# A change to a kernel

A Trainium2 kernel in raw Bass. Each change is traced through the code before it is run; then its result is given, and at the end why.

## The inputs

From the reference program:

~~~python
D_MODEL = 1024
BATCH = 1
SEQ = 256
DEPTH = 2
CHUNK = 64
MIX_WIDTH = D_MODEL
N_MIXERS = 4
GROUP_WIDTH = MIX_WIDTH // N_MIXERS
POOL_WINDOWS = (2, 4, 8, 16)
POOL_GROUP = GROUP_WIDTH // len(POOL_WINDOWS)
SGU_HEADS = 4
SGU_BLOCK = 128
SGU_HEAD_DIM = GROUP_WIDTH // SGU_HEADS
LRU_BLOCKS = 4
LRU_BLOCK_DIM = GROUP_WIDTH // LRU_BLOCKS
CONV_WIDTH = 4
LRU_C = 8.0
HGRN_HEADS = 4
HGRN_HEAD_DIM = GROUP_WIDTH // HGRN_HEADS
N_IN_SLICES = 9
IN_WIDTH = N_IN_SLICES * GROUP_WIDTH
D_FF = 7 * D_MODEL // 2
N_EXPERTS = 8
TOP_K = 2
N_DENSE = (DEPTH + 1) // 2
N_MOE = DEPTH // 2
EPS = 1e-6
MIN_FORGET = 1e-30
kernel_name = 'hybrid_stream_block'
~~~

The reference program's inputs, by name, type and shape:

~~~text
x: float32 [1, 256, 1024]
c: float32 [1, 1024]
w_mod: float32 [2, 1024, 6144]
b_mod: float32 [2, 6144]
norm_mix: float32 [2, 1024]
norm_ffn: float32 [2, 1024]
norm_final: float32 [1024]
w_in: float32 [2, 1024, 2304]
w_out: float32 [2, 1024, 1024]
pool_w: float32 [2, 4, 64, 64]
pool_scale: float32 [2, 256]
pool_out_norm: float32 [2, 256]
sgu_ws: float32 [2, 4, 128, 128]
sgu_b: float32 [2, 4, 128]
sgu_out_norm: float32 [2, 256]
conv_w: float32 [2, 4, 256]
conv_b: float32 [2, 256]
lru_wa: float32 [2, 4, 64, 64]
lru_ba: float32 [2, 256]
lru_wx: float32 [2, 4, 64, 64]
lru_bx: float32 [2, 256]
lru_lambda: float32 [2, 256]
lru_out_norm: float32 [2, 256]
hgrn_gamma: float32 [2, 256]
hgrn_out_norm: float32 [2, 256]
ffn_w1: float32 [1, 1024, 3584]
ffn_w3: float32 [1, 1024, 3584]
ffn_w2: float32 [1, 3584, 1024]
router_w: float32 [1, 1024, 8]
router_b: float32 [1, 8]
moe_w1: float32 [1, 8, 1024, 3584]
moe_w3: float32 [1, 8, 1024, 3584]
moe_w2: float32 [1, 8, 3584, 1024]
~~~

## The kernel

This version passes the check below. Parts that the changes do not touch are left out, as marked.

~~~python
from contextlib import ExitStack
import concourse.bass as bass
from concourse import mybir
P = 128
D = 1024
KB = D // P
T = 256
TT = T // P
DEPTH = 2
G = 256
CB = G // P
HD = 64
# ... lines 13 to 17 left out
W = 512
NJ = DFF // W
HB = W // P
NE = 8
SLOTS = P
EPS = 1e-6
MIN_FORGET = 1e-30
C = 16
# ... lines 26 to 35 left out
X = mybir.AxisListType.X
# ... lines 37 to 55 left out
HIGHS = 3
assert UNITS % HIGHS == 0
QUARTERS = [u for j in range(NJ + 1) for u in
# ... lines 59 to 68 left out
MOE_ORDER = []
for _J in range(len(GROUPS_OF)):
    MOE_ORDER += _ups(_J)
    if _J:
# ... lines 73 to 79 stand in the diff
    def __init__(self, sem, names):
        self.sem, self.names = sem, names
        self.count = 0
        self.index = {n: i + 1 for i, n in enumerate(names)}
    def at(self, name, rep=0):
        return rep * len(self.names) + self.index[name]
    def said(self, name):
# ... lines 87 to 92 stand in the diff
N_CONSTS = 81
CHAIN = CB * (NC - 1)
STEPS = {
# ... lines 96 to 150 left out
        ("q").split(),
# ... lines 152 to 163 stand in the diff
        ("c").split(),
    "slot_v":
        ("pos none").split(),
# ... lines 167 to 173 left out
        ("s0 s1 spread ah0 ah1 s2 s3 ah2 ah3 s4 s5 ah4 ah5 s6 ah6").split(),
# ... lines 175 to 195 stand in the diff
    with ctx:
        def sb(name, shape, dt=F32):
            return ctx.enter_context(nc.sbuf_tensor(name, shape, dt))
        def sem(name):
            return ctx.enter_context(nc.semaphore(name))
# ... lines 201 to 208 left out
        xn = sb("xn", [P, TT, D])
# ... lines 210 to 212 left out
        gate_row = sb("gate_row", [P, D])
        consts = sb("consts", [P, 7, P])
        ident, ones, head_ones, triu, lower, before, iota_f = (consts[:, i, :] for i in range(7))
# ... lines 216 to 219 left out
        eps_col = sb("eps_col", [P, 1])
        params = sb("params", [P, DEPTH, NROWS])
        c_row = sb("c_row", [KB, P])
        c_act = sb("c_act", [P, KB])
        lru_k = sb("lru_k", [P, DEPTH, 2, CB])
        floor_col = sb("floor_col", [P, DEPTH, 3, CB])
# ... lines 226 to 231 stand in the diff
        shared.enter_context(nc.sbuf_tensor("mod_acc_place", [P, 2, D], F32R))
# ... lines 233 to 235 left out
        h_t = low.enter_context(nc.sbuf_tensor("h_t", [P, KB, T], F32))
# ... lines 237 to 242 left out
        band_b = low.enter_context(nc.sbuf_tensor("band_b", [P, NH, P], F32))
# ... lines 244 to 247 left out
        prow = tmp[0:NROWS, 0, 0:DEPTH * P].rearrange("p (l n) -> p l n", l=DEPTH)
        low.close()
# ... lines 250 to 256 stand in the diff
        dispatch = mb("dispatch", [P, 2, TT, SLOTS])
# ... lines 258 to 264 stand in the diff
        act_low = mb("act_low", [P, 2, W], F32R)
        y_high = mb("y_high", [P, D], F32R)
# ... lines 267 to 274 stand in the diff
        bank = [ctx.enter_context(nc.psum_tensor(f"bank{i}", [P, W], F32)) for i in range(8)]
# ... lines 276 to 279 left out
        s_blk = sem("blocks_loaded")
        s_ws = sem("ws_loaded")
        s_gate = sem("gate_bias_loaded")
        s_router = sem("router_loaded")
        high_made = sem("high_made")
        low_made = sem("low_made")
        unit_used = sem("unit_used")
        s_const = sem("constants_made")
        s_out = sem("out_stored")
        s_early = sem("first_half_landed")
        def steps(name):
            return Steps(sem(name), STEPS[name])
# ... lines 292 to 298 left out
        res_v = steps("res_v")
# ... lines 300 to 302 left out
        route_v, route_a, route_t = steps("route_v"), steps("route_a"), steps("route_t")
        disp_v, choice_v = steps("disp_v"), steps("choice_v")
        slot_v, slot_a, gather_t = steps("slot_v"), steps("slot_a"), steps("gather_t")
# ... lines 306 to 312 stand in the diff
        def mark(ins, s, name):
            s.said(name)
# ... lines 315 to 329 left out
        def mod_summed(l, n, half=1):
# ... lines 331 to 374 left out
        def moe_low(u, i):
            return ring_low[:, (NPRE + u * NCH + i) % RING, :]
# ... lines 377 to 380 left out
        def unit_at(r, m):
            return r * UNITS + m + 1
        def used_at(r, m):
            return r * UNITS + m + 1
        def quarter(tensor, u):
            kind, j, hb = u
# ... lines 387 to 390 left out
        def quarter_high(m):
            t = tmp_r[:, 6 + 2 * (m % HIGHS):8 + 2 * (m % HIGHS), :].rearrange("p a n -> p (a n)")
            if QUARTERS[m][0] == "w2":
                return t.rearrange("p (o n) -> p o n", o=1)
# ... lines 395 to 402 stand in the diff
            return q == 0 and g * PAIR + u == 0
        def is_last(q, g, u):
            return q == 0 and g * PAIR + u == NE - 1
        block = ctx.enter_context(nc.Block())
        @block.sync
        def _(eng):
# ... lines 409 to 423 left out
            def load_pass(q):
                for c in range(NE * NCH):
# ... lines 426 to 438 left out
                    else:
                        cols = len(GROUPS_OF[j]) * W
                        k = KB * W // cols
# ... lines 442 to 455 stand in the diff
                for k, w in enumerate((a["pool_w"], a["lru_wa"], a["lru_wx"])):
# ... lines 457 to 510 left out
            pos = band_b[:, 0, 0:1]
            made(eng.memset(band_a[:, :, :], 1.0))
            for g, win in enumerate(WINDOWS):
# ... lines 514 to 517 left out
                for m, n in ((band_a[:, g, :], EDGE), (band_b[:, g, :], P)):
                    made(eng.affine_select(out=m, in_=m, compare_op=ALU.is_ge, fill=0.0, base=0,
                                           pattern=[[1, n]], channel_multiplier=-1))
                    made(eng.affine_select(out=m, in_=m, compare_op=ALU.is_ge, fill=0.0, base=win - 1,
# ... lines 522 to 527 stand in the diff
            load_blocks(1)
            eng.wait_ge(mix_v.sem, mix_v.at("yd1", 0))
            load_mask(1)
            eng.wait_ge(res_v.sem, res_v.at("r7", 1))
# ... lines 532 to 541 stand in the diff
            mm = nc.tensor.matmul
            def row_sum_columns(l, part):
                n = MOD_PARTS.index(part)
# ... lines 545 to 580 left out
            def h_made(q, k):
                s, name = {0: (norm_a, "h1"), 2: (norm_v, "h3"), 4: (norm_a, "h5"), 6: (norm_v, "h7")}[k]
                eng.wait_ge(s.sem, s.at(name, q))
# ... lines 584 to 742 left out
            def ffn():
                for m, (kind, j, hb) in enumerate(QUARTERS):
# ... lines 745 to 765 left out
                    else:
# ... lines 767 to 774 left out
                        for tt in range(TT):
                            for half in range(2):
                                o, c, t = bank[4 + 2 * tt + half][:, :], slice(half * W, (half + 1) * W), slice(tt * P, (tt + 1) * P)
                                mm(o, high[:, t], w_h[:, 0, c], start=j == 0 and hb == 0, stop=False)
                                mm(o, high[:, t], w_l[:, 0, c], start=False, stop=False)
                                ins = mm(o, low_[:, t], w_h[:, 0, c], start=False, stop=j == NJ - 1 and hb == HB - 1)
# ... lines 781 to 801 stand in the diff
                for k in range(4):
# ... lines 803 to 821 left out
            def one_expert(q, g, u):
                r = expert(q, g, u)
                old = combined(q, r)
                def three(out_, x_h, x_l, w_h, w_l, first, last):
                    mm(out_, x_h, w_h, start=first, stop=False)
                    mm(out_, x_h, w_l, start=False, stop=False)
                    return mm(out_, x_l, w_h, start=False, stop=last)
# ... lines 829 to 834 left out
                            eng.wait_ge(fill_v.sem, fill_v.at("lb" if half else "la", r))
# ... lines 836 to 854 left out
                def down(j):
                    i = MOE_ORDER.index(("w2", j, 0))
                    eng.wait_ge(moe_v.sem, moe_v.at(f"al{j}", r))
                    w_l = moe_low(u, i).rearrange("p (b n) -> p b n", n=D)
                    for part in range(2):
                        m = 2 * i + part
                        w_h = w_high[:, m % HIGHS, :].rearrange("p (b n) -> p b n", n=D)
                        eng.wait_ge(low_made, unit_at(r, m))
                        for half in range(2):
                            c = slice(half * W, (half + 1) * W)
                            for bb in range(HB // 2):
                                hb = part * HB // 2 + bb
                                h = slice(hb * P, (hb + 1) * P)
                                ins = three(bank[4 + half][:, :], act_high[:, j % 2, h], act_low[:, j % 2, h],
# ... lines 869 to 874 stand in the diff
                else:
# ... lines 876 to 882 stand in the diff
                eng.wait_ge(moe_a.sem, moe_a.at("s1", r))
                up(1, "w1", 0)
                turn(0)
                eng.wait_ge(moe_a.sem, moe_a.at("spread", r))
# ... lines 887 to 893 stand in the diff
# ... lines 894 to 914 left out
                up(3, "w1", 0)
                up(3, "w3", 2)
# ... lines 917 to 932 stand in the diff
# ... lines 933 to 944 left out
                    mark(ins.then_inc(pre_t.sem, 1), pre_t, "rows")
# ... lines 946 to 960 left out
        def _(eng):
# ... lines 962 to 997 left out
                    done(eng, tt_(mod_tmp[:, :], b, bias, ALU.add).then_inc(mod_e.sem, 1), mod_e, "add", rep)
# ... lines 999 to 1005 left out
            def gate(l, which, b):
                rep = 2 * l + which
                eng.wait_ge(s_gate, 16 * (rep + 1))
                eng.wait_ge(gate_t.sem, gate_t.at("sum", rep))
                for half in range(2):
                    g = gate_row[:, half * W:(half + 1) * W]
                    done(eng, tt_(g, b[half][:, :], g, ALU.add).then_inc(gate_v.sem, 1), gate_v, f"g{half}", rep)
# ... lines 1013 to 1019 left out
            def norm_h(q):
                for b in (1, 3):
                    eng.wait_ge(norm_t.sem, norm_t.at(f"t{b}", q))
                    for i in range(2):
                        k = 2 * b + i
                        done(eng, ts_(h_t[:, k, :], bank[4 + b][:, i * T:(i + 1) * T],
# ... lines 1026 to 1032 stand in the diff
                        eng.wait_ge(s.sem, s.at(name, last))
                    c = slice(half * W, (half + 1) * W)
                    done(eng, tt_(t, src[n], gate_row[:, c], ALU.mult).then_inc(res_v.sem, 1),
                         res_v, f"r{2 * n}", rep)
                    done(eng, tt_(x[:, tt, c], x[:, tt, c], t, ALU.add).then_inc(res_v.sem, 1),
                         res_v, f"r{2 * n + 1}", rep)
# ... lines 1039 to 1136 left out
                eng.wait_ge(mix_a.sem, mix_a.at("a1", l))
                v(tt_(t(11), t(10), t(10), ALU.mult).then_inc(mix_v.sem, 1), "a2")
# ... lines 1139 to 1144 left out
                v(tt_(t(9), t(11), t(9), ALU.mult).then_inc(mix_v.sem, 1), "bb")
# ... lines 1146 to 1244 left out
            def at_low(j):
                eng.wait_ge(part_a.sem, part_a.at(f"a{j}"))
                a0 = 2 + 2 * (j % 2)
# ... lines 1248 to 1263 stand in the diff
                    done_(tt_(eq, src, wide_(m), ALU.is_equal).then_inc(route_v.sem, 1), f"eq{n}")
                    done_(stt(out=cand, in0=eq, scalar=-100.0, in1=ids, op0=ALU.mult, op1=ALU.add).then_inc(route_v.sem, 1),
                          f"cand{n}")
                    done_(nc.vector.tensor_reduce(f1, cand, X, ALU.min).then_inc(route_v.sem, 1), f"first{n}")
# ... lines 1268 to 1271 left out
                done_(tt_(sel, sel1, sel2, ALU.add).then_inc(route_v.sem, 1), "sel")
                done_(tt_(d, m2, m1, ALU.subtract).then_inc(route_v.sem, 1), "diff")
                done_(nc.vector.tensor_copy(chosen[:, 1, 0:NE, :].rearrange("p e t -> p t e"), sel).then_inc(route_v.sem, 1),
                      "ch1")
                eng.wait_ge(route_t.sem, route_t.at("pos"))
# ... lines 1277 to 1281 left out
                done_(ts_(r, er, 1.0, None, ALU.add).then_inc(route_v.sem, 1), "one")
                done_(nc.vector.reciprocal(r, r).then_inc(route_v.sem, 1), "w1")
                done_(tt_(er, er, r, ALU.mult).then_inc(route_v.sem, 1), "w2")
                done_(tt_(w, sel1, wide_(r), ALU.mult).then_inc(route_v.sem, 1), "sw1")
                done_(tt_(wt, sel2, wide_(er), ALU.mult).then_inc(route_v.sem, 1), "sw2")
                done_(tt_(wt, wt, w, ALU.add).then_inc(route_v.sem, 1), "wt")
# ... lines 1288 to 1301 stand in the diff
                    done(eng, ts_(dispatch[:, u, tt, :], iota_f, chosen[:, 0, e, tt:tt + 1],
                                  chosen[:, 1, e, tt:tt + 1], ALU.is_equal, ALU.mult).then_inc(disp_v.sem, 1),
                         disp_v, f"d{tt}", rep)
            def dispatch_again(e, u, rep):
# ... lines 1306 to 1308 left out
                for tt in range(TT):
                    done(eng, ts_(dispatch[:, u, tt, :], iota_f, choice[:, u, 0, tt:tt + 1],
                                  choice[:, u, 1, tt:tt + 1], ALU.is_equal, ALU.mult).then_inc(disp_v.sem, 1),
                         disp_v, f"d{tt}", rep)
            def low(r, u, m):
                c = slice(m % 2 * (KB * W // 2), (m % 2 + 1) * (KB * W // 2))
# ... lines 1315 to 1337 stand in the diff
                    old = combined(q, r)
                    first, last = is_first(q, g, u), is_last(q, g, u)
                    old_weight = choice[:, (u + 1) % 2, 2, :] if q else chosen[:, 2, r - 1, :] if r else None
                    def product(j):
                        eng.wait_ge(moe_a.sem, moe_a.at(f"s{j}", r))
                        eng.wait_ge(unit_used, used_at(r, last_unit("w3", j // 2)))
                        done(eng, tt_(act_m[:, j % 2, :], act_s[:, j % 2, :], bank[2 + j % 2][:, :], ALU.mult).then_inc(moe_v.sem, 1),
                             moe_v, f"m{j}", r)
                    def act_lows(j):
                        eng.wait_ge(moe_a.sem, moe_a.at(f"ah{j}", r))
# ... lines 1348 to 1361 stand in the diff
                            if q:
# ... lines 1363 to 1369 left out
                            product(m - 16)
# ... lines 1371 to 1382 stand in the diff
                        if m == 37:
# ... lines 1384 to 1386 left out
            def experts(q):
                if q:
                    done(eng, ts_(chosen[:, 0, 0:NE, :], chosen[:, 0, 0:NE, :], float(-SLOTS), None, ALU.add).then_inc(slot_v.sem, 1),
                         slot_v, "pos")
# ... lines 1391 to 1396 stand in the diff
                    fill_low(part, q * NE, 0)
# ... lines 1398 to 1400 left out
                else:
# ... lines 1402 to 1409 stand in the diff
            mod_part(0, 1)
            eng.wait_ge(pre_t.sem, pre_t.at("rows"))
# ... lines 1412 to 1435 left out
            pv(tt_(e1, e0, e1, ALU.add).then_inc(pre_v.sem, 1), "c1")
# ... lines 1437 to 1447 left out
            for l in range(DEPTH):
# ... lines 1449 to 1460 left out
                if l == 0:
# ... lines 1462 to 1484 stand in the diff
                        eng.wait_ge(res_v.sem, res_v.at(f"r{4 * tt + 3}", after))
                    done(eng, act(unused, x[:, tt, :], ACT.Square, accum_out=norm_s[:, 0, tt:tt + 1]).then_inc(s.sem, 1),
                         s, f"sq{tt}", rep)
                    done(eng, act(norm_s[:, 1, tt:tt + 1], norm_s[:, 0, tt:tt + 1], ACT.Sqrt, bias=eps_col[:, 0:1],
                                  scale=1.0 / D).then_inc(s.sem, 1), s, f"rt{tt}", rep)
            def norm(q):
# ... lines 1491 to 1493 left out
                for b in (0, 2):
                    eng.wait_ge(norm_t.sem, norm_t.at(f"t{b}", q))
                    for i in range(2):
                        k = 2 * b + i
                        done(eng, act(h_t[:, k, :], bank[4 + b][:, i * T:(i + 1) * T], ACT.Identity,
                                      bias=mod_col[:, 2 * q, k:k + 1], scale=mod_col[:, 2 * q + 1, k:k + 1]).then_inc(norm_a.sem, 1),
# ... lines 1500 to 1513 left out
                eng.wait_ge(mix_v.sem, mix_v.at("b1", l))
# ... lines 1515 to 1625 left out
            def at_highs(j):
                eng.wait_ge(ffn_v.sem, ffn_v.at("a1", j))
                if j >= 2:
                    eng.wait_ge(ffn_u.sem, ffn_u.at("q", QUARTER["w2", j - 2, 3]))
# ... lines 1630 to 1646 stand in the diff
                if m % 2 == 0:
                    moe_arrived(eng, q, g, u, m // 2)
                if q or r or m >= HIGHS:
                    eng.wait_ge(unit_used, used_at(r, m - HIGHS))
                c = slice(m % 2 * (KB * W // 2), (m % 2 + 1) * (KB * W // 2))
# ... lines 1652 to 1658 stand in the diff
                    r = expert(q, g, u)
                    old = combined(q, r)
                    first, last = is_first(q, g, u), is_last(q, g, u)
# ... lines 1662 to 1665 left out
                    def gated(j):
# ... lines 1667 to 1669 left out
                        done(eng, act(act_s[:, j % 2, :], bank[j % 2][:, :], ACT.Silu).then_inc(moe_a.sem, 1),
                             moe_a, f"s{j}", r)
                    for m in range(UNITS):
# ... lines 1673 to 1679 stand in the diff
                        if m == 10:
                            eng.wait_ge(moe_t.sem, moe_t.at("spread", r))
                            done(eng, act(spread[:, :], bank[7][:, 0:T], ACT.Copy).then_inc(moe_a.sem, 1),
# ... lines 1683 to 1688 left out
                        if m == 22:
                            act_highs(2)
# ... lines 1691 to 1700 stand in the diff
                        if m == 36:
# ... lines 1702 to 1704 left out
            def experts(q):
                if q:
                    eng.wait_ge(disp_v.sem, disp_v.at("d1", NE))
# ... lines 1708 to 1722 stand in the diff
                     pre_a, "gexp")
                done(eng, act(small[:, 6, 0:DEPTH * CB], small[:, 1, 0:DEPTH * CB], ACT.Exp, scale=-1.0).then_inc(pre_a.sem, 1),
# ... lines 1725 to 1770 left out
            eng.wait_ge(gate_t.sem, gate_t.at("sum", 2 * DEPTH - 1))
            for m in range(HIGHS):
                high(0, 0, 0, m)
# ... lines 1774 to 1783 stand in the diff
        'router_b', 'moe_w1', 'moe_w3', 'moe_w2']
_OUTS = [((1, T, D), 'float32')]
# ... lines 1786 to 1800 left out
~~~

## The check

Each version is built for the chip and then run in the instruction-level simulator with its race detector on. The run must end, and the outputs must be finite and agree with the reference within bounds. A version can fail by a data race, a semaphore race, a deadlock, NaN or inf, wrong values, a read of memory that it has not written, or a refusal by the build. The simulator fills memory that was never written with NaN and refuses most reads of bytes that still belong to an earlier tile.

## Change 1, to the kernel above

~~~diff
--- before.py
+++ after.py
@@ -73,7 +73,7 @@
         MOE_ORDER += [("w2", j, 0) for j in GROUPS_OF[_J - 1]]
 MOE_ORDER += [("w2", j, 0) for j in GROUPS_OF[-1]]
 assert len(MOE_ORDER) == NCH
-COMBINE_BANKS = (6, 7, 4, 5)
+COMBINE = ((0, 0, 6), (1, 0, 4), (0, 1, 7), (1, 1, 5))
 def last_unit(kind, J):
     return max(2 * i + 1 for i, c in enumerate(MOE_ORDER) if c[:2] == (kind, J))
 class Steps:
@@ -87,6 +87,7 @@
         assert self.names[self.count % len(self.names)] == name, (self.names[self.count % len(self.names)], name)
         self.count += 1
 N_ROW_LOADS = 17
+STORES = 3
 FIRST_CONSTS = 10
 DVE_K = 6
 MIX_CONSTS = 22
@@ -152,12 +153,12 @@
     "ffn_u":
         ("q").split(),
     "route_v":
-        ("lg max0 eq0 cand0 first0 pick0 lg2 max1 eq1 cand1 first1 pick1 sel diff ch1 ch0 one w1 w2 sw1 sw2 wt ch2 "
+        ("lgt lg max0 eq0 cand0 first0 pick0 lg2 max1 eq1 cand1 first1 pick1 sel diff ch1 ch0 one w1 w2 sw1 sw2 wt ch2 "
          "most most_i idle").split(),
     "route_a":
         ("exp").split(),
     "route_t":
-        ("logits pos most").split(),
+        ("rows logits pos most").split(),
     "disp_v":
         ("d0 d1").split(),
     "choice_v":
@@ -175,21 +176,23 @@
     "moe_t":
         ("spread t0 t1 t2 t3 t4 t5 t6").split(),
     "comb_v":
-        ("yl0 yl1").split(),
+        ("yg0 yg1 yl0 yl1").split(),
     "comb_a":
         ("yh0 yh1").split(),
     "comb_t":
-        ("c0 c1 c2 c3").split(),
+        ("c00 c10 c01 c11").split(),
     "fill_v":
         ("la lb").split(),
     "fill_a":
         ("x0 x1 x2 x3 h0 x4 x5 x6 x7 h1").split(),
     "sum_v":
-        ("a0 a1 a2 a3").split(),
+        ("a00 a10 a01 a11").split(),
+    "half_t":
+        ("y").split(),
     "end_v":
-        ("rc0 out0 rc1 out1").split(),
+        ("rc0 o00 o01 rc1 o10 o11").split(),
     "end_a":
-        ("sq0 rt0 sq1 rt1").split(),
+        ("table sq00 b0 sq10 b1 sq01 rt0 sq11 rt1").split(),
 }
 def hybrid_stream_block(nc, a, out):
     ctx = ExitStack()
@@ -226,6 +229,8 @@
         small = sb("small", [P, 16, 8])
         sgu_bias = sb("sgu_bias", [NH, P])
         norm_s = sb("norm_s", [P, 4, TT])
+        router = sb("router", [P, KB, NE])
+        router_bias = sb("router_bias", [NE, 1])
         low = ExitStack()
         shared = ExitStack()
         h_low = shared.enter_context(nc.sbuf_tensor("h_low", [P, KB, T], F32R))
@@ -250,7 +255,7 @@
         moe_mem = ExitStack()
         def mb(name, shape, dt=F32):
             return moe_mem.enter_context(nc.sbuf_tensor(name, shape, dt))
-        x_slots = mb("x_slots", [P, 4, SLOTS])
+        x_slots = mb("x_slots", [P, KB, SLOTS])
         x_high = mb("x_high", [P, 2, KB, SLOTS], F32R)
         w_high = mb("w_high", [P, HIGHS, KB * W // 2], F32R)
         x_low = mb("x_low", [P, 2, KB, SLOTS], F32R)
@@ -258,7 +263,7 @@
         choice = mb("choice", [P, 2, 3, TT])
         chosen = mb("chosen", [P, 3, NE + 1, TT])
         spread = mb("spread", [P, T], F32R)
-        moe_sum = mb("moe_sum", [P, TT, D])
+        final_row = mb("final_row", [P, D])
         act_s = mb("act_s", [P, 2, W])
         act_m = mb("act_m", [P, 2, W])
         act_high = mb("act_high", [P, 2, W], F32R)
@@ -267,8 +272,7 @@
         y_low = mb("y_low", [P, D], F32R)
         route = mb("route", [P, 14, TT, NE])
         route_c = mb("route_c", [P, 6, TT, 1])
-        router = mb("router", [P, KB, NE])
-        router_bias = mb("router_bias", [1, NE])
+        logits_t = mb("logits_t", [NE, T])
         most = mb("most", [P, 4])
         most_i = mb("most_i", [P, 1], I32)
         moe_mem.close()
@@ -306,7 +310,7 @@
         moe_v, moe_a, moe_t = steps("moe_v"), steps("moe_a"), steps("moe_t")
         comb_v, comb_a, comb_t = steps("comb_v"), steps("comb_a"), steps("comb_t")
         fill_v, fill_a, sum_v = steps("fill_v"), steps("fill_a"), steps("sum_v")
-        end_v, end_a = steps("end_v"), steps("end_a")
+        end_v, end_a, half_t = steps("end_v"), steps("end_a"), steps("half_t")
         def done(eng, ins, s, name, rep=0):
             s.said(name)
             eng.wait_ge(s.sem, s.at(name, rep))
@@ -395,8 +399,12 @@
             return t.rearrange("p (k n) -> p k n", n=P)
         def gated_high(j):
             return tmp_r[:, 12:14, :] if j % 2 else at_high[:, :, :]
+        def out_place(tt):
+            return (act_s if tt == 0 else act_m)[:, :, :].rearrange("p a n -> p (a n)")
         def expert(q, g, u):
             return q * NE + g * PAIR + u
+        def last_sum(rep):
+            return combined(rep, expert(rep, 0, NE))
         def combined(q, r):
             return r - 1 + q
         def is_first(q, g, u):
@@ -442,14 +450,19 @@
                         src = we.rearrange("(k p) n -> p k n", p=P)[:, half * k:(half + 1) * k, j * WIDE:j * WIDE + cols]
                         dst = place.rearrange("p (k n) -> p k n", n=cols)
                     eng.dma_start(dst, src).then_inc(landed[(NPRE + c) % RING], 16)
+            def store(rep):
+                for tt, half in ((0, None), (1, 0), (1, 1)):
+                    c = slice(0, D) if half is None else slice(half * W, (half + 1) * W)
+                    eng.wait_ge(end_v.sem, end_v.at(f"o{tt}{1 if half is None else half}", rep))
+                    eng.dma_start(out[0, tt * P:(tt + 1) * P, c], out_place(tt)[:, c]).then_inc(s_out, 16)
             load_pass(0)
+            store(0)
             eng.wait_ge(route_v.sem, route_v.at("most_i"))
             with eng.If(eng.value_load(most_i[0:1, 0:1], min_val=0, max_val=T) > SLOTS):
                 load_pass(1)
-            for tt in range(TT):
-                eng.wait_ge(end_v.sem, end_v.at(f"out{tt}"))
-                eng.dma_start(out[0, tt * P:(tt + 1) * P, :], xn[:, tt, :]).then_inc(s_out, 16)
-            eng.wait_ge(s_out, 16 * TT)
+                store(1)
+                eng.wait_ge(s_out, 2 * 16 * STORES)
+            eng.wait_ge(s_out, 16 * STORES)
         @block.gpsimd
         def _(eng):
             def load_blocks(l):
@@ -522,6 +535,8 @@
                                            pattern=[[-1, n]], channel_multiplier=1))
                     made(eng.tensor_tensor(m[:, 0:P], m[:, 0:P], ident, ALU.subtract))
             assert consts_made == N_CONSTS
+            eng.dma_start(router[:, :, :], a["router_w"][0].rearrange("(k p) e -> p k e", p=P)).then_inc(s_router, 16)
+            eng.dma_start(router_bias[:, :], a["router_b"].rearrange("o e -> e o")).then_inc(s_router, 16)
             eng.wait_ge(res_v.sem, res_v.at("r7", 0))
             load_gate(0, "g2")
             eng.wait_ge(mix_t.sem, mix_t.at("apool", 0))
@@ -532,10 +547,7 @@
             load_gate(1, "g1")
             eng.wait_ge(res_v.sem, res_v.at("r7", 2))
             load_gate(1, "g2")
-            eng.dma_start(router[:, :, :], a["router_w"][0].rearrange("(k p) e -> p k e", p=P)).then_inc(s_router, 16)
-            eng.dma_start(router_bias[:, :], a["router_b"][0:1, :]).then_inc(s_router, 16)
-            eng.wait_ge(res_v.sem, res_v.at("r7", 2 * DEPTH - 1))
-            eng.dma_start(gate_row[:, :], a["norm_final"].rearrange("(o d) -> o d", o=1).to_broadcast([P, D]))\
+            eng.dma_start(final_row[:, :], a["norm_final"].rearrange("(o d) -> o d", o=1).to_broadcast([P, D]))\
                .then_inc(s_gate, 16)
         @block.tensor
         def _(eng):
@@ -781,21 +793,23 @@
                     mark(ins.then_inc(ffn_u.sem, 1), ffn_u, "q")
             def routing():
                 eng.wait_ge(s_router, 32)
+                for k in range(KB):
+                    if k % 2 == 0:
+                        h_made(3, k)
+                    ins = mm(bank[2][0:NE, 0:T], router[:, k, :], h_t[:, k, :], start=k == 0, stop=k == KB - 1)
+                mark(ins.then_inc(route_t.sem, 1), route_t, "rows")
+                eng.wait_ge(route_v.sem, route_v.at("lgt", 0))
                 for tt in range(TT):
-                    for k in range(KB):
-                        if tt == 0 and k % 2 == 0:
-                            h_made(3, k)
-                        mm(bank[2][:, tt * NE:(tt + 1) * NE], h_t[:, k, tt * P:(tt + 1) * P], router[:, k, :],
-                           start=k == 0, stop=False)
-                    ins = mm(bank[2][:, tt * NE:(tt + 1) * NE], ones[0:1, :], router_bias[:, :], start=False, stop=True)
+                    ins = nc.tensor.transpose(bank[3][:, tt * NE:(tt + 1) * NE], logits_t[:, tt * P:(tt + 1) * P],
+                                              ident[0:NE, 0:NE])
                 mark(ins.then_inc(route_t.sem, 1), route_t, "logits")
                 eng.wait_ge(route_v.sem, route_v.at("sel", 0))
                 mm(bank[2][:, 64:64 + NE], before, route[:, 8, 0, :], start=True, stop=True)
                 mm(bank[2][:, 64 + NE:64 + 2 * NE], ones, route[:, 8, 0, :], start=True, stop=False)
                 ins = mm(bank[2][:, 64 + NE:64 + 2 * NE], before, route[:, 8, 1, :], start=False, stop=True)
                 mark(ins.then_inc(route_t.sem, 1), route_t, "pos")
-                mm(bank[3][:, 0:NE], ones, route[:, 8, 0, :], start=True, stop=False)
-                ins = mm(bank[3][:, 0:NE], ones, route[:, 8, 1, :], start=False, stop=True)
+                mm(bank[3][:, 64:64 + NE], ones, route[:, 8, 0, :], start=True, stop=False)
+                ins = mm(bank[3][:, 64:64 + NE], ones, route[:, 8, 1, :], start=False, stop=True)
                 mark(ins.then_inc(route_t.sem, 1), route_t, "most")
                 eng.wait_ge(gate_v.sem, gate_v.at("g1", 2 * DEPTH - 1))
             def gather(b, u, first, name):
@@ -869,6 +883,25 @@
                                             w_h[:, bb, c], w_l[:, hb, c], j == 0 and hb == 0,
                                             j == NJ - 1 and hb == HB - 1)
                         ins.then_inc(unit_used, 1)
+                def last_down(j):
+                    i = MOE_ORDER.index(("w2", j, 0))
+                    eng.wait_ge(moe_v.sem, moe_v.at(f"al{j}", r))
+                    w_l = moe_low(u, i).rearrange("p (b n) -> p b n", n=D)
+                    for half in range(2):
+                        c = slice(half * W, (half + 1) * W)
+                        for part in range(2):
+                            m = 2 * i + part
+                            w_h = w_high[:, m % HIGHS, :].rearrange("p (b n) -> p b n", n=D)
+                            eng.wait_ge(low_made, unit_at(r, m))
+                            for bb in range(HB // 2):
+                                hb = part * HB // 2 + bb
+                                h = slice(hb * P, (hb + 1) * P)
+                                ins = three(bank[4 + half][:, :], act_high[:, j % 2, h], act_low[:, j % 2, h],
+                                            w_h[:, bb, c], w_l[:, hb, c], False, hb == HB - 1)
+                            if half:
+                                ins.then_inc(unit_used, 1)
+                        if half == 0:
+                            mark(ins.then_inc(half_t.sem, 1), half_t, "y")
                 up(0, "w1", 0)
                 if is_first(q, g, u):
                     eng.wait_ge(route_v.sem, route_v.at("most"))
@@ -876,7 +909,7 @@
                     combine(old)
                 up(0, "w3", 2)
                 if not is_first(q, g, u):
-                    eng.wait_ge(sum_v.sem, sum_v.at("a1", old))
+                    eng.wait_ge(sum_v.sem, sum_v.at("a01", old))
                 for tt in range(TT):
                     ins = nc.tensor.transpose(bank[7][:, tt * P:(tt + 1) * P], dispatch[:, u, tt, :], ident)
                 mark(ins.then_inc(moe_t.sem, 1), moe_t, "spread")
@@ -887,7 +920,7 @@
                 turn(1)
                 up(1, "w3", 2)
                 if not is_first(q, g, u):
-                    eng.wait_ge(sum_v.sem, sum_v.at("a3", old))
+                    eng.wait_ge(sum_v.sem, sum_v.at("a11", old))
                 down(0)
                 down(1)
                 turn(2)
@@ -917,16 +950,20 @@
                 down(4)
                 turn(6)
                 down(5)
-                down(6)
+                if is_last(q, g, u):
+                    last_down(6)
+                else:
+                    down(6)
             def combine(rep):
-                eng.wait_ge(comb_a.sem, comb_a.at("yh0", rep))
-                eng.wait_ge(comb_v.sem, comb_v.at("yl1", rep))
-                for n, b in enumerate(COMBINE_BANKS):
-                    tt, half = n // 2, n % 2
+                for tt, half, b in COMBINE:
+                    if tt == 0:
+                        eng.wait_ge(comb_a.sem, comb_a.at(f"yh{half}", rep))
                     mm(bank[b][:, :], spread[:, tt * P:(tt + 1) * P], y_high[:, half * W:(half + 1) * W],
                        start=True, stop=False)
+                    if tt == 0:
+                        eng.wait_ge(comb_v.sem, comb_v.at(f"yl{half}", rep))
                     mark(mm(bank[b][:, :], spread[:, tt * P:(tt + 1) * P], y_low[:, half * W:(half + 1) * W],
-                            start=False, stop=True).then_inc(comb_t.sem, 1), comb_t, f"c{n}")
+                            start=False, stop=True).then_inc(comb_t.sem, 1), comb_t, f"c{tt}{half}")
             eng.wait_ge(s_const, FIRST_CONSTS)
             eng.wait_ge(s_c, 16)
             mark(nc.tensor.transpose(bank[2][:, 0:KB], c_row[:, :], ident[0:KB, 0:KB]).then_inc(pre_t.sem, 1),
@@ -1026,7 +1063,7 @@
                                       mod_col[:, 2 * q + 1, k:k + 1], mod_col[:, 2 * q, k:k + 1], ALU.mult, ALU.add).then_inc(norm_v.sem, 1),
                              norm_v, f"h{k}", q)
             def residual(rep, src, waits):
-                t = h_t[:, 0:2, :].rearrange("p k t -> p (k t)") if rep < 3 else act_s[:, 0, :]
+                t = h_t[:, 0:2, :].rearrange("p k t -> p (k t)")
                 for n in range(4):
                     tt, half = n // 2, n % 2
                     for s, name, last in waits[n]:
@@ -1248,16 +1285,17 @@
                 done(eng, tt_(tmp_r[:, a0:a0 + 2, :], tmp[:, a0:a0 + 2, :], gated_high(j).bitcast(F32),
                               ALU.subtract).then_inc(part_v.sem, 1), part_v, f"a{j}")
             def routing():
-                low(0, 0, 0)
-                gate(1, 1, (bank[0], bank[1]))
                 done_ = lambda ins, name: done(eng, ins, route_v, name)
                 R = route
                 lg, eq, cand, sel1, lg2, sel2, w, pos, sel, wt = (R[:, i, :, :] for i in range(10))
                 m1, f1, m2, d, r, er = (route_c[:, i, :, :] for i in range(6))
                 wide_ = lambda c: c.to_broadcast([P, TT, NE])
                 ids = iota_f[:, 0:NE].unsqueeze(1).to_broadcast([P, TT, NE])
+                eng.wait_ge(route_t.sem, route_t.at("rows"))
+                done_(ts_(logits_t[:, :], bank[2][0:NE, 0:T], router_bias[:, 0:1], None, ALU.add).then_inc(route_v.sem, 1),
+                      "lgt")
                 eng.wait_ge(route_t.sem, route_t.at("logits"))
-                done_(nc.vector.tensor_copy(lg, bank[2][:, 0:TT * NE].rearrange("p (t e) -> p t e", t=TT)).then_inc(route_v.sem, 1),
+                done_(nc.vector.tensor_copy(lg, bank[3][:, 0:TT * NE].rearrange("p (t e) -> p t e", t=TT)).then_inc(route_v.sem, 1),
                       "lg")
                 for n, (src, m, s) in enumerate(((lg, m1, sel1), (lg2, m2, sel2))):
                     done_(nc.vector.tensor_reduce(m, src, X, ALU.max).then_inc(route_v.sem, 1), f"max{n}")
@@ -1288,14 +1326,15 @@
                 done_(nc.vector.tensor_copy(chosen[:, 2, 0:NE, :].rearrange("p e t -> p t e"), wt).then_inc(route_v.sem, 1),
                       "ch2")
                 eng.wait_ge(route_t.sem, route_t.at("most"))
-                done_(nc.vector.tensor_reduce(most[:, 0:1], bank[3][:, 0:NE], X, ALU.max).then_inc(route_v.sem, 1),
+                done_(nc.vector.tensor_reduce(most[:, 0:1], bank[3][:, 64:64 + NE], X, ALU.max).then_inc(route_v.sem, 1),
                       "most")
                 done_(nc.vector.tensor_copy(most_i[:, :], most[:, 0:1]).then_inc(route_v.sem, 1), "most_i")
                 done_(nc.vector.memset(chosen[:, :, NE, :], 0.0).then_inc(route_v.sem, 1), "idle")
+                gate(1, 1, (bank[0], bank[1]))
             def fill_low(part, rep, u):
                 eng.wait_ge(fill_a.sem, fill_a.at(f"h{part}", rep))
                 k = 4 * part
-                done(eng, tt_(x_low[:, u, k:k + 4, :], x_slots[:, :, :], x_high[:, u, k:k + 4, :].bitcast(F32),
+                done(eng, tt_(x_low[:, u, k:k + 4, :], x_slots[:, k:k + 4, :], x_high[:, u, k:k + 4, :].bitcast(F32),
                               ALU.subtract).then_inc(fill_v.sem, 1), fill_v, "lb" if part else "la", rep)
             def dispatch_of(e, u, rep):
                 for tt in range(TT):
@@ -1315,23 +1354,26 @@
                 eng.wait_ge(high_made, unit_at(r, m))
                 tt_(moe_low(u, m // 2)[:, c], moe_slot(u, m // 2)[:, c], w_high[:, m % HIGHS, :].bitcast(F32),
                     ALU.subtract).then_inc(low_made, 1)
+            def y_gates(rep, q, r):
+                for half in range(2):
+                    if half == 0 and isinstance(r, int) and r == NE and q == 0:
+                        eng.wait_ge(half_t.sem, half_t.at("y"))
+                    else:
+                        eng.wait_ge(unit_used, used_at(r, -1))
+                    done(eng, tt_(act_m[:, half, :], bank[4 + half][:, :], gate_row[:, half * W:(half + 1) * W],
+                                  ALU.mult).then_inc(comb_v.sem, 1), comb_v, f"yg{half}", rep)
             def y_lows(rep):
                 for half in range(2):
                     c = slice(half * W, (half + 1) * W)
                     eng.wait_ge(comb_a.sem, comb_a.at(f"yh{half}", rep))
-                    done(eng, tt_(y_low[:, c], bank[4 + half][:, :], y_high[:, c].bitcast(F32),
+                    done(eng, tt_(y_low[:, c], act_m[:, half, :], y_high[:, c].bitcast(F32),
                                   ALU.subtract).then_inc(comb_v.sem, 1), comb_v, f"yl{half}", rep)
-            def sums(rep, weight, which, fresh=False):
-                for n in which:
-                    b = COMBINE_BANKS[n]
-                    eng.wait_ge(comb_t.sem, comb_t.at(f"c{n}", rep))
-                    m = moe_sum[:, n // 2, n % 2 * W:(n % 2 + 1) * W]
-                    if fresh:
-                        ins = ts_(m, bank[b][:, :], weight[:, n // 2:n // 2 + 1], None, ALU.mult)
-                    else:
-                        ins = stt(out=m, in0=bank[b][:, :], scalar=weight[:, n // 2:n // 2 + 1], in1=m,
-                                  op0=ALU.mult, op1=ALU.add)
-                    done(eng, ins.then_inc(sum_v.sem, 1), sum_v, f"a{n}", rep)
+            def sums(rep, weight, which):
+                for tt, half, b in COMBINE[which]:
+                    eng.wait_ge(comb_t.sem, comb_t.at(f"c{tt}{half}", rep))
+                    m = x[:, tt, half * W:(half + 1) * W]
+                    done(eng, stt(out=m, in0=bank[b][:, :], scalar=weight[:, tt:tt + 1], in1=m,
+                                  op0=ALU.mult, op1=ALU.add).then_inc(sum_v.sem, 1), sum_v, f"a{tt}{half}", rep)
             def two_experts(q, g):
                 for u in range(PAIR):
                     r = expert(q, g, u)
@@ -1348,14 +1390,16 @@
                         done(eng, tt_(act_low[:, j % 2, :], bank[6 + j % 2][:, :], act_high[:, j % 2, :].bitcast(F32),
                                       ALU.subtract).then_inc(moe_v.sem, 1), moe_v, f"al{j}", r)
                     for m in range(UNITS):
+                        if m == 2 and not first:
+                            y_gates(old, q, r)
                         if not first or m >= HIGHS:
                             low(r, u, m)
                         if m == 2 and not first:
                             y_lows(old)
                         if m == 6 and not first:
-                            sums(old, old_weight, (0, 1), is_first(q, g, u - 1))
+                            sums(old, old_weight, slice(0, 2))
                         if m == 7 and not first:
-                            sums(old, old_weight, (2, 3), is_first(q, g, u - 1))
+                            sums(old, old_weight, slice(2, 4))
                         if m in (10, 11):
                             product(m - 10)
                         if m == 12:
@@ -1371,12 +1415,10 @@
                         if m == 22:
                             act_lows(2)
                             act_lows(3)
-                        if m == 29 and not last:
-                            fill_low(0, r + 1, (u + 1) % 2)
                         if m in (30, 31):
                             product(m - 26)
-                        if m == 32 and not last:
-                            fill_low(1, r + 1, (u + 1) % 2)
+                        if m in (33, 35) and not last:
+                            fill_low((m - 33) // 2, r + 1, (u + 1) % 2)
                         if m == 34:
                             act_lows(4)
                             act_lows(5)
@@ -1391,6 +1433,7 @@
                     dispatch_again(0, 0, NE)
                     done(eng, nc.vector.memset(choice[:, 1, :, :], 0.0).then_inc(slot_v.sem, 1), slot_v, "none")
                 else:
+                    low(0, 0, 0)
                     low(0, 0, 1)
                     low(0, 0, 2)
                 for part in range(2):
@@ -1402,8 +1445,19 @@
                     with eng.Fori(0, NE // PAIR) as g:
                         two_experts(q, g)
                 end = combined(q, expert(q, 0, NE))
+                y_gates(end, q, expert(q, 0, NE))
                 y_lows(end)
-                sums(end, choice[:, 1, 2, :] if q else chosen[:, 2, NE - 1, :], range(4))
+                sums(end, choice[:, 1, 2, :] if q else chosen[:, 2, NE - 1, :], slice(0, 4))
+            def final(rep):
+                for tt in range(TT):
+                    eng.wait_ge(end_a.sem, end_a.at(f"rt{tt}", rep))
+                    done(eng, nc.vector.reciprocal(norm_s[:, 2, tt:tt + 1], norm_s[:, 1, tt:tt + 1]).then_inc(end_v.sem, 1),
+                         end_v, f"rc{tt}", rep)
+                    for half in range(2):
+                        c = slice(half * W, (half + 1) * W)
+                        done(eng, stt(out=out_place(tt)[:, c], in0=x[:, tt, c], scalar=norm_s[:, 2, tt:tt + 1],
+                                      in1=final_row[:, c], op0=ALU.mult, op1=ALU.mult).then_inc(end_v.sem, 1),
+                             end_v, f"o{tt}{half}", rep)
             eng.wait_ge(pre_a.sem, pre_a.at("c"))
             mod_part(0, 0)
             norm_x(0)
@@ -1462,23 +1516,19 @@
                     ffn()
                     residual(1, [bank[4 + n][:, :] for n in range(4)], [[(ffn_u, "q", len(QUARTERS) - 1)]] * 4)
             routing()
+            eng.wait_ge(s_gate, 16 * (2 * DEPTH + 1))
             experts(0)
+            final(0)
             with eng.If(eng.value_load(most_i[0:1, 0:1], min_val=0, max_val=T) > SLOTS):
+                eng.wait_ge(s_out, 16 * STORES)
                 experts(1)
-            residual(3, [moe_sum[:, n // 2, n % 2 * W:(n % 2 + 1) * W] for n in range(4)], [[]] * 4)
-            eng.wait_ge(s_gate, 16 * (2 * DEPTH + 1))
-            for tt in range(TT):
-                eng.wait_ge(end_a.sem, end_a.at(f"rt{tt}"))
-                done(eng, nc.vector.reciprocal(norm_s[:, 2, tt:tt + 1], norm_s[:, 1, tt:tt + 1]).then_inc(end_v.sem, 1),
-                     end_v, f"rc{tt}")
-                done(eng, stt(out=xn[:, tt, :], in0=x[:, tt, :], scalar=norm_s[:, 2, tt:tt + 1], in1=gate_row[:, :],
-                              op0=ALU.mult, op1=ALU.mult).then_inc(end_v.sem, 1), end_v, f"out{tt}")
+                final(1)
         @block.scalar
         def _(eng):
             act = nc.scalar.activation
             def mean_square(s, rep, after):
                 for tt in range(TT):
-                    unused = xn[:, tt, :] if after == 3 else h_t[:, KB // 2:, :].rearrange("p k t -> p (k t)")
+                    unused = h_t[:, KB // 2:, :].rearrange("p k t -> p (k t)")
                     if after is None:
                         eng.wait_ge(s_x, 16)
                     else:
@@ -1630,17 +1680,18 @@
                 a0 = 2 + 2 * (j % 2)
                 done(eng, act(gated_high(j), tmp[:, a0:a0 + 2, :], ACT.Copy).then_inc(part_a.sem, 1),
                      part_a, f"a{j}")
-            def fill_half(b, part, rep, u):
-                eng.wait_ge(gather_t.sem, gather_t.at(f"g{part}", rep))
-                if part:
-                    eng.wait_ge(fill_v.sem, fill_v.at("la", rep))
-                for k in range(4):
-                    kb = 4 * part + k
-                    done(eng, act(x_slots[:, k, :], b[:, k * P:(k + 1) * P], ACT.Identity,
+            def fill_two(b, first, rep):
+                eng.wait_ge(gather_t.sem, gather_t.at(f"g{first // 4}", rep))
+                if first == 0 and not (isinstance(rep, int) and rep == 0):
+                    eng.wait_ge(fill_v.sem, fill_v.at("lb", rep - 1))
+                for kb in (first, first + 1):
+                    k = kb % 4
+                    done(eng, act(x_slots[:, kb, :], b[:, k * P:(k + 1) * P], ACT.Identity,
                                   bias=mod_col[:, 6, kb:kb + 1], scale=mod_col[:, 7, kb:kb + 1]).then_inc(fill_a.sem, 1),
                          fill_a, f"x{kb}", rep)
-                k = 4 * part
-                done(eng, act(x_high[:, u, k:k + 4, :], x_slots[:, :, :], ACT.Copy).then_inc(fill_a.sem, 1),
+            def fill_high(part, rep, u):
+                k = slice(4 * part, 4 * part + 4)
+                done(eng, act(x_high[:, u, k, :], x_slots[:, k, :], ACT.Copy).then_inc(fill_a.sem, 1),
                      fill_a, f"h{part}", rep)
             def high(q, g, u, m):
                 r = expert(q, g, u)
@@ -1652,7 +1703,8 @@
                 act(w_high[:, m % HIGHS, :], moe_slot(u, m // 2)[:, c], ACT.Copy).then_inc(high_made, 1)
             def y_highs(rep):
                 for half in range(2):
-                    done(eng, act(y_high[:, half * W:(half + 1) * W], bank[4 + half][:, :], ACT.Copy).then_inc(comb_a.sem, 1),
+                    eng.wait_ge(comb_v.sem, comb_v.at(f"yg{half}", rep))
+                    done(eng, act(y_high[:, half * W:(half + 1) * W], act_m[:, half, :], ACT.Copy).then_inc(comb_a.sem, 1),
                          comb_a, f"yh{half}", rep)
             def two_experts(q, g):
                 for u in range(PAIR):
@@ -1673,7 +1725,6 @@
                         if not first or m >= HIGHS:
                             high(q, g, u, m)
                         if m == 2 and not first:
-                            eng.wait_ge(unit_used, used_at(r, -1))
                             y_highs(old)
                         if m in (6, 7):
                             gated(m - 6)
@@ -1691,10 +1742,15 @@
                             act_highs(3)
                         if m in (26, 27):
                             gated(m - 22)
-                        if m == 28 and not last:
-                            fill_half(bank[6], 0, r + 1, (u + 1) % 2)
+                        if m in (28, 29) and not last:
+                            fill_two(bank[6], 2 * (m - 28), r + 1)
+                        if m == 30 and not last:
+                            fill_high(0, r + 1, (u + 1) % 2)
+                            fill_two(bank[7], 4, r + 1)
                         if m == 31 and not last:
-                            fill_half(bank[7], 1, r + 1, (u + 1) % 2)
+                            fill_two(bank[7], 6, r + 1)
+                        if m == 32 and not last:
+                            fill_high(1, r + 1, (u + 1) % 2)
                         if m == 34:
                             act_highs(4)
                             act_highs(5)
@@ -1708,15 +1764,31 @@
                     done(eng, act(spread[:, :], dispatch[:, 0, :, :].rearrange("p t n -> p (t n)"), ACT.Copy).then_inc(slot_a.sem, 1),
                          slot_a, "spread")
                 for part in range(2):
-                    fill_half(bank[4 + part], part, q * NE, 0)
+                    fill_two(bank[4 + part], 4 * part, q * NE)
+                    fill_two(bank[4 + part], 4 * part + 2, q * NE)
+                    fill_high(part, q * NE, 0)
                 if q == 0:
                     for g in range(NE // PAIR):
                         two_experts(q, g)
                 else:
                     with eng.Fori(0, NE // PAIR) as g:
                         two_experts(q, g)
-                eng.wait_ge(unit_used, used_at(expert(q, 0, NE), -1))
                 y_highs(combined(q, expert(q, 0, NE)))
+            def final(rep):
+                unused = x_slots[:, 0:W // SLOTS, :].rearrange("p k n -> p (k n)")
+                done(eng, act(norm_s[:, 1, 0:1], eps_col[:, 0:1], ACT.Sqrt).then_inc(end_a.sem, 1), end_a, "table", rep)
+                for tt in range(TT):
+                    eng.wait_ge(sum_v.sem, sum_v.at(f"a{tt}0", last_sum(rep)))
+                    done(eng, act(unused, x[:, tt, 0:W], ACT.Square, accum_out=norm_s[:, 0, tt:tt + 1]).then_inc(end_a.sem, 1),
+                         end_a, f"sq{tt}0", rep)
+                    done(eng, act(norm_s[:, 3, tt:tt + 1], norm_s[:, 0, tt:tt + 1], ACT.Identity, bias=eps_col[:, 0:1],
+                                  scale=1.0 / D).then_inc(end_a.sem, 1), end_a, f"b{tt}", rep)
+                for tt in range(TT):
+                    eng.wait_ge(sum_v.sem, sum_v.at(f"a{tt}1", last_sum(rep)))
+                    done(eng, act(unused, x[:, tt, W:D], ACT.Square, accum_out=norm_s[:, 0, tt:tt + 1]).then_inc(end_a.sem, 1),
+                         end_a, f"sq{tt}1", rep)
+                    done(eng, act(norm_s[:, 1, tt:tt + 1], norm_s[:, 0, tt:tt + 1], ACT.Sqrt, bias=norm_s[:, 3, tt:tt + 1],
+                                  scale=1.0 / D).then_inc(end_a.sem, 1), end_a, f"rt{tt}", rep)
             def layer_constants():
                 eng.wait_ge(pre_v.sem, pre_v.at("gd1"))
                 done(eng, act(small[:, 5, 0:2 * CB], small[:, 4, 0:2 * CB], ACT.Exp).then_inc(pre_a.sem, 1),
@@ -1774,10 +1846,12 @@
             eng.wait_ge(route_v.sem, route_v.at("diff"))
             done(eng, act(route_c[:, 5, :, :], route_c[:, 3, :, :], ACT.Exp).then_inc(route_a.sem, 1), route_a, "exp")
             experts(0)
+            final(0)
             eng.wait_ge(route_v.sem, route_v.at("most_i"))
             with eng.If(eng.value_load(most_i[0:1, 0:1], min_val=0, max_val=T) > SLOTS):
+                eng.wait_ge(s_out, 16 * STORES)
                 experts(1)
-            mean_square(end_a, 0, 3)
+                final(1)
 _INS = ['x', 'c', 'w_mod', 'b_mod', 'norm_mix', 'norm_ffn', 'norm_final', 'w_in', 'w_out', 'pool_w', 'pool_scale',
         'pool_out_norm', 'sgu_ws', 'sgu_b', 'sgu_out_norm', 'conv_w', 'conv_b', 'lru_wa', 'lru_ba', 'lru_wx', 'lru_bx',
         'lru_lambda', 'lru_out_norm', 'hgrn_gamma', 'hgrn_out_norm', 'ffn_w1', 'ffn_w3', 'ffn_w2', 'router_w',
~~~

### Trace

1. Hunks in order.
 - `COMBINE_BANKS` becomes `COMBINE` with (tt, half, bank) = (0,0,6), (1,0,4), (0,1,7), (1,1,5).
 - `STORES = 3` is new, as are the step names `lgt`, `rows`, `yg0/1`, `a00..a11`, `half_t` and the end steps.
 - `router` and `router_bias` (now [8,1]) become permanent. `x_slots` doubles. `moe_sum` gives way to `final_row`. `logits_t` is new.
 - Sync: `store(0)` and `store(1)` read `act_s`/`act_m`.
 - GpSimd: the router DMAs are issued earlier. The `norm_final` DMA goes to `final_row` without the `r7` wait of rep 3.
 - Tensor: `routing` is transposed (banks 2, 3), `last_down` is new, and `a01`/`a11` waits and the `combine` order change.
 - Vector: `gate(1,1)` goes to the end of `routing`; `y_gates`, `sums` into `x`, later `fill_low` and `final` follow.
 - Scalar: `fill_two`/`fill_high`, `y_highs` from `act_m`, and `final`.

2. Routing. `rows` writes bank2[0:8, 0:256] over k = 0..7. `lgt` waits for it and adds a per-partition bias on 8 partitions. The transposes wait for `lgt` and write bank 3 columns 0:8 and 8:16 using an 8x8 identity. `lg` reads them. The later products into bank 2 columns 64:80 wait for `sel`, which follows `lg`, and bank 3 columns 64:72 come after that too. The Vector reads of bank 3 are over by then, so no collision appears. The bias DMA puts one value on each of partitions 0..7, and `s_router` is waited at its full total of 32.

3. Moving `gate(1,1)`: does Tensor block? Its `routing` ends with a wait on `g1` of rep 3, placed after `most`. Vector needs only `sum` and `s_gate` in `gate`, while its earlier routing steps need `pos` and `most`, both issued before that Tensor wait. No cycle follows. `low(0,0,0)` moves to `experts`, ahead of low 1 and 2, so the unit counts keep their order.

4. Does the `a01` wait close a cycle? `a01` comes at Vector trip m = 7, after low(7), hence after high(7), which needs unit 4 used. With 42 units in 21 chunks, a two-wide `up` takes two chunks, four units: `up(0,"w1")` covers 0..3 and `up(0,"w3")` covers 4..7. Tensor has therefore used unit 4 before it waits for `a01`. At m = 2, `y_gates` needs only the previous expert's units, `y_highs` follows high 2 and waits for `yg0`/`yg1`, and `y_lows` follows low 2 and waits for `yh0`/`yh1`. `combine` stands after units 0..3. This closes.

5. Banks in `combine`. Bank 6 is first; bank 4 is next, after `yh0` and `yl0`, hence after `yg0` read bank 4. Bank 5 is written after `yh1`, so after `yg1`. Bank 7 is reused by the spread transposes after `a01`, its reader. Banks 4 and 5 are reused by `down(0)` after `a11`. Names alternate a00, a10 at m = 6 and a01, a11 at m = 7, agreeing with `STEPS`.

6. `act_m` reuse. `y_gates` overwrites it after `act_lows` of the previous expert has waited for the matching `ah`. `product(0)` at m = 10 follows `y_lows`, which waited for both `yh`. `out_place` is written after the last sums. In pass 1 both Vector and Scalar wait for `s_out` 48 before reuse. The second stores need `end_v` of rep 1, so they cannot supply that 48.

7. `last_down(6)`: i = 20, units 40 and 41, both within a ring of three. Half 0 finishes bank 4 and marks `half_t`, while half 1 writes bank 5; Vector then reads bank 4 only. `unit_used` rises twice, as in `down`. `y_gates(end, 0, 8)` takes the `half_t` branch for half 0 only. No fault appears.

8. `fill_two` for rep 1 waits for `lb` of rep 0, so neither half of `x_slots` is overwritten while Vector reads it. Rep 8 waits for `lb` of rep 7, which was produced at r = 6. `fill_low` at m = 33 and 35 waits for h0 and h1, made at m = 30 and 32. The waits guarding banks 6 and 7 in later turns are among the omitted lines.

9. The end. `sq00` is followed by `b0`, which copies the scaled half sum before `sq01` replaces column 0. The square root adds that bias, giving the full mean plus eps. `last_sum(0)` = 7 and `last_sum(1)` = 16 match the reps of `sums`. `final(1)` runs after the further additions. The arithmetic holds.

10. `s_gate`. Four gate loads raise it to 16, 32, 48 and 64; `final_row` raises it to 80. The consumer in `gate` is `eng.wait_ge(s_gate, 16 * (rep + 1))`, that is 64 for rep 3. GpSimd now runs `load_gate(1, "g2")` and then at once `eng.dma_start(final_row[:, :], ...).then_inc(s_gate, 16)`. Can the second DMA be in flight while 64 is still awaited? The removed line `eng.wait_ge(res_v.sem, res_v.at("r7", 2 * DEPTH - 1))` kept them apart, since rep 3 of the residual followed `gate(1,1)`. No printed line replaces it. The new Vector wait for 80 stands after `gate(1,1)`.

11. With 48 already counted, 10 increments from the gate load and 6 from `final_row` make 64 while part of `gate_row` is missing. The Trainium skill, on DMA semaphores, says two DMAs in flight on one semaphore can satisfy the first's count early, and that being issued from one queue does not order completion. Moving `gate(1,1)` later changes likelihood only. The body of `load_gate` is omitted; every printed separation between gate loads is a wait before the call.

12. `final_row` memory is placed over closed `low` storage, written after `r7` of rep 2. The exact tensors beneath it are left out, so nothing is concluded there.

13. The one fault found is the `s_gate` wait for 64, which increments of either of two unordered DMAs can meet. The early read of `gate_row` is its consequence. The forecast is a semaphore race, with some doubt over the omitted `load_gate` body.

Verdict before the run: it fails with a semaphore race (chance of passing: 20 in 100).

### Result

The version failed with a semaphore race.

~~~text
SemaphoreRace: DVE (I-12421) waits for semaphore $111 gate_bias_loaded >= 64, which can be met by Pool (I-1057) (incremented it to 64) and also by Pool (I-1058) (incremented it to 80): on hardware the wait may pass after either.
~~~

## Trying a fix

Steps 10 and 11 found this fault: the DVE wait for gate_bias_loaded >= 64 counts the fourth gate load (Pool I-1057), while the final_row load (I-1058, to 80) is ordered after neither. A Pool wait for 64 between them supplies the order and keeps the early load.

~~~diff
--- before.py
+++ after.py
@@ -548,4 +548,5 @@
             eng.wait_ge(res_v.sem, res_v.at("r7", 2))
             load_gate(1, "g2")
+            eng.wait_ge(s_gate, 16 * 2 * DEPTH)
             eng.dma_start(final_row[:, :], a["norm_final"].rearrange("(o d) -> o d", o=1).to_broadcast([P, D]))\
                .then_inc(s_gate, 16)
~~~

GpSimd now issues the final_row load only after all 64 increments have landed, so its own 16 follow every increment that the DVE wait counts. The Vector wait for 80 is still reachable, and Pool waits on nothing that needs its later work. The risk is the storage under final_row: its earlier owner stands in left-out lines, and a data race there could have been hidden. A pass is more likely than not. Chance of passing: 80 in 100.

The patched version passed the check.

The pass confirms the repair. The patch cures the fault: the `final_row` increments now come after the 64 that the Vector wait counts. It gives up only the overlap of the `final_row` load with the fourth gate load; the early load stays. The body of `load_gate` is left out, but the message has Pool (I-1057) bring the count to 64 just before the `final_row` load brings it to 80, which makes it the DMA of the fourth gate load. The pass reports no race under `final_row` in the check; the patched version was not run on a chip.

## Why change 1 failed

The deciding rule is in the message and on the Trainium skill's DMA page: with two DMAs in flight on one semaphore, early increments of the later one can fill the count of the earlier. Before the change, the wait on rep 3 of `r7` came after `gate(1, 1, ...)` and protected the count.

A chip could be harmed: `gate` could read stale bytes of `gate_row`. No run shows wrong values.

The trace in hindsight. Steps 10 and 11 decided it, and they hold. Recounted: 3 × 16 + 10 + 6 = 64, five loads give 80, `last_sum` gives 7 and 16, and the last w2 chunk uses units 40 and 41. The result settles the doubt of step 11 about the omitted body of `load_gate`: nothing there orders the `final_row` DMA after the gate load. Step 12 left the storage under `final_row` open. Step 8 left the guards of banks 6 and 7 to omitted lines. The patched version passes with the `final_row` storage and those guards unchanged, which settles them for the check only. The trace named no second fault.

To carry over. When a DMA is added or moved earlier, list every wait on the semaphore that it increments, and check for each smaller target that the DMA can start only after that wait, or after the increments that it counts.
